# A change to a kernel

A Trainium2 kernel in raw Bass. Each change is traced through the code before it is run; then its result is given, and at the end why.

## The inputs

From the reference program:

~~~python
D_MODEL = 1024
BATCH = 1
SEQ = 512
DEPTH = 1
D_MIX = D_MODEL
D_LRU = D_MIX // 2
D_CONV = D_MIX - D_LRU
LRU_HEADS = 8
LRU_HEAD_DIM = D_LRU // LRU_HEADS
LRU_CONV_WIDTH = 4
LRU_C = 8.0
LRU_A_MIN = 0.9
LRU_A_MAX = 0.999
CONV_GROUPS = 8
CONV_GROUP_DIM = D_CONV // CONV_GROUPS
CONF_KERNEL = 31
PEER_HEADS = 8
PEER_N_KEYS = 128
PEER_N_EXPERTS = PEER_N_KEYS ** 2
PEER_D_QUERY = 256
PEER_HALF = PEER_D_QUERY // 2
PEER_TOPK = 16
PEER_BLOCK = 128
EPS = 1e-6
DEPTH_2 = 2
N_A_LAYERS = DEPTH_2 // 2
N_B_LAYERS = DEPTH_2 - N_A_LAYERS
MEM_TOKENS = 256
D_FF = 2816
HEAD_DIM = 64
MEM_HEADS = 4
MEM_WIDTH = MEM_HEADS * HEAD_DIM
MLSTM_HEADS = 4
MLSTM_HEAD_DIM = 192
MLSTM_WIDTH = MLSTM_HEADS * MLSTM_HEAD_DIM
MLSTM_CHUNK = 128
CONV_WIDTH = 4
DILATED_GROUPS = ((128, 1), (512, 4), (2048, 16))
HEADS_PER_GROUP = 4
N_DIL_HEADS = HEADS_PER_GROUP * len(DILATED_GROUPS)
DIL_WIDTH = N_DIL_HEADS * HEAD_DIM
A_IN_WIDTH = 4 * MLSTM_WIDTH + 2 * MLSTM_HEADS + MEM_WIDTH
def setup_inputs(seed=0):
    out = dict(first_inputs(seed))
    for name, value in second_inputs(seed + 1).items():
        if name != "x":
            out[name + "_2"] = value
    return out
def setup_inputs(seed=0):
    import zlib
    import numpy as np
    out = dict(_drawn_inputs(seed))
    spreads = {}
    factors = {'lru_b_rg': 6.167,
     'lru_b_ig': 5.49,
     'beta_lru': 3.066,
     'beta_conv': 2.846,
     'ffn1_norm_2': 4.884,
     'ffn2_norm_2': 5.554,
     'mix_norm_2': 4.38,
     'mem_norm_2': 8.0,
     'mem_q_norm_2': 8.0,
     'mem_k_norm_2': 8.0,
     'a_h_norm_2': 5.69,
     'b_q_norm_2': 8.0,
     'kv_norm_2': 8.0,
     'kv_k_norm_2': 8.0,
     'rel_bias_2': 3.005}
    for name, (base, spread) in spreads.items():
        noise = np.random.default_rng([zlib.crc32(name.encode()), seed]).standard_normal(out[name].shape)
        drawn = base * np.exp(spread * noise) if base else spread * noise
        out[name] = __import__('jax').numpy.asarray(drawn.astype(out[name].dtype))
    for name, factor in factors.items():
        out[name] = (out[name] * factor).astype(out[name].dtype)
    return out
~~~

## The kernel

This version passes the check below. Parts that the changes do not touch are left out, as marked.

~~~python
import itertools
from contextlib import ExitStack
import concourse.bass as bass
import numpy as np
from concourse import mybir
FP = mybir.dt.float32
FR = mybir.dt.float32r
BF = mybir.dt.bfloat16
U32 = mybir.dt.uint32
ALU = mybir.AluOpType
ACT = mybir.ActivationFunctionType
AX = mybir.AxisListType.X
P = 128
# ... lines 14 to 16 left out
TT = T // P
# ... lines 18 to 21 left out
CONF_TAPS, CONF_LEFT = 31, 15
HEADS, KEYS, TOPK = 8, 128, 16
HP = 2 * HEADS
# ... lines 25 to 27 left out
FC = FF // P
MEM_T, MEM_HEADS, HD = 256, 4, 64
LAYERS = 2
ATT_SCALE = HD ** -0.5
ML_HEADS, ML_HD = 4, 192
ML_W = ML_HEADS * ML_HD
ML_CHUNKS = ML_W // P
ML_TAPS = 4
DIL_HEADS, DIL_PER_GROUP = 12, 4
DIL_W = DIL_HEADS * HD
# ... lines 38 to 41 left out
SLOTS = 4
PANEL = DC * P
PARTS = 2
HALF = PANEL // 2
VEC = {}
def _vec_columns():
    at = 0
# ... lines 49 to 61 left out
class Machine:
    def __init__(self, nc, ctx):
# ... lines 64 to 68 left out
        self.w_hi = self.tensor("weight_high", PARTS, PANEL, dt=FR)
        self.w_lo = self.tensor("weight_low", PARTS, PANEL, dt=FR)
        self.sum = self.tensor("residual_squares", T)
# ... lines 72 to 75 left out
        self.bank = [self.banks[:, b, :] for b in range(8)]
# ... lines 77 to 79 left out
        self.high = self.sem("panels_high")
        self.low = self.sem("panels_low")
        self.used = self.sem("panels_used")
        self.half_high = self.sem("panels_half_high")
# ... lines 84 to 100 left out
    def v(self, name, column=0):
        at = VEC[name] + column
        return self.vec[:, at:at + 1]
class Space:
    def __init__(self, m, ctx, name, floats):
        self.m, self.floats, self.at = m, floats, 0
        m.spaces += 1
        self.region = m.tensor(f"{name}_space{m.spaces}", floats, ctx=ctx)
    def cut(self, at, *dims):
        n = int(np.prod(dims))
        assert at + n <= self.floats, (at, dims)
        flat = self.region[:, at:at + n]
# ... lines 113 to 117 left out
    def take(self, *dims):
        view = self.cut(self.at, *dims)
        self.at += int(np.prod(dims))
        return view
class Scratch:
    def __init__(self, space, at):
        self.space, self.at = space, at
    def cut(self, at, *dims):
        return self.space.cut(self.at + at, *dims)
class Count:
    def __init__(self, m, name, total):
        self.sem, self.base = m.sem(name), m.reached[name] if name in m.reached else 0
        m.reached[name] = self.base + total
class Order:
    def __init__(self, sem):
        self.sem, self.n = sem, 0
    def step(self, eng, ins):
        ins.then_inc(self.sem, 1)
        self.n += 1
# ... lines 137 to 142 stand in the diff
    return dram[bass.ds(j, 1), :, column:column + (width or PANEL)].rearrange("o p n -> p (o n)")
def load_panel(m, sp, p, s, source, width=PANEL):
    sp.wait_ge(m.low, low_count(p - SLOTS))
    sp.dma_start(m.ring[:, s, 0:width], source).then_inc(m.loaded[s], 16)
def split_high(m, act, p, s, width=PANEL):
    turn, k = p
    act.wait_ge(m.loaded[s], turn * 16 + 16)
    act.wait_ge(m.half_used, turn * SLOTS + used_count(k - PARTS))
    m.nc.scalar.activation(m.w_hi[:, s % PARTS, 0:HALF], m.ring[:, s, 0:HALF], ACT.Copy).then_inc(m.half_high, 1)
    act.wait_ge(m.used, turn * SLOTS + used_count(k - PARTS))
    m.nc.scalar.activation(m.w_hi[:, s % PARTS, HALF:width], m.ring[:, s, HALF:width], ACT.Copy).then_inc(m.high, 1)
def split_next(m, act, turn, s, width=PANEL):
    if s + 1 < SLOTS:
        split_high(m, act, (turn, s + 1), s + 1, width)
    else:
        split_high(m, act, (turn + 1, 0), 0, width)
def split_low(m, pool, n, widths=(PANEL,)):
    first = m.panels
    body = len(widths) * SLOTS if len(widths) > 1 else SLOTS
    with pool.Fori(0, n // body) as i:
        for k in range(body):
            s, width = k % SLOTS, widths[k % len(widths)]
            split_low_panel(m, pool, i * body + (first + k), s, width)
def split_low_panel(m, pool, p, s, width=PANEL):
    for ready, done, at in ((m.half_high, m.half_low, slice(0, HALF)), (m.high, m.low, slice(HALF, width))):
        pool.wait_ge(ready, p + 1)
        m.nc.gpsimd.tensor_tensor(m.w_lo[:, s % PARTS, at], m.ring[:, s, at], m.w_hi[:, s % PARTS, at].bitcast(FP),
# ... lines 170 to 185 stand in the diff
    return ins
def n_hi(m, tokens=slice(0, T)):
    return lambda c: m.n_hi[:, c, tokens]
def n_lo(m, tokens=slice(0, T)):
    return lambda c: m.n_lo[:, c, tokens]
def weight_panels(m, sp, dram, n, ahead):
    if n > SLOTS:
        with sp.Fori(1, n // SLOTS) as i:
# ... lines 194 to 197 left out
def panel_products(m, pe, n, tokens=slice(0, T), source=None):
    first, fill0 = m.panels, m.fills // SLOTS
    width = tokens.stop - tokens.start
    hi, lo = source or (n_hi(m, tokens), n_lo(m, tokens))
    with pe.Fori(0, n // SLOTS) as i:
        for s in range(SLOTS):
            pe.wait_ge(m.bank_free[s], i + (fill0 + 1))
            part_products(m, pe, i * SLOTS + low_count(first + s), m.bank[s][:, 0:width], s, DC, hi, lo, True, True)\
                .then_inc(m.used, 1)
def add_squares(m, dve, c):
    x = m.x[:, c, :]
    sq = m.sum if c == 0 else m.square[:, c % 2, :]
    m.vector_order.step(dve, m.nc.vector.tensor_tensor(sq[:, :] if c == 0 else sq, x, x, ALU.mult))
    if c:
        m.vector_order.step(dve, m.nc.vector.tensor_tensor(m.sum[:, :], m.sum[:, :], sq, ALU.add))
def start(m, io, ahead):
# ... lines 214 to 216 left out
    with nc.Block() as block:
        @block.sync
        def _(sp):
# ... lines 220 to 223 left out
            sp.sem_inc(m.low, SLOTS)
            sp.sem_inc(m.half_low, SLOTS)
# ... lines 226 to 235 left out
        def _(pe):
            pe.sem_inc(m.used, PARTS)
            pe.sem_inc(m.half_used, PARTS)
            pe.sem_inc(m.hidden, 2)
            for b in range(SLOTS):
                pe.sem_inc(m.bank_free[b], 1)
# ... lines 242 to 244 left out
def rms(m, src, dst, gain, chunks, width, scratch=None, residual=False):
# ... lines 246 to 251 left out
    high = Count(m, "norm_high", chunks)
    total = m.bank[7]
    with ExitStack() as ctx:
        space = scratch or Space(m, ctx, "norm", 10 * width)
        sq, out = space.cut(0, 4, width), space.cut(0, 8, width)
        root, inv = space.cut(8 * width, width), space.cut(9 * width, width)
        with nc.Block() as block:
            @block.scalar
            def _(act):
                for c in range(0 if residual else chunks):
                    if c >= 4:
                        act.wait_ge(summed.sem, summed.base + c - 3)
                    nc.scalar.activation(sq[:, c % 4, :], src(c), ACT.Square).then_inc(squared.sem, 1)
                act.wait_ge(summed.sem, summed.base + sums)
                nc.scalar.activation(root, total[:, 0:width], ACT.Sqrt, bias=m.eps,
                                     scale=1.0 / (chunks * P)).then_inc(rooted.sem, 1)
                if not callable(dst):
                    input_high(m, act, chunks, lambda c: out[:, c, :], dst, scaled, high)
                elif residual:
                    for c in range(chunks):
                        act.wait_ge(scaled.sem, scaled.base + c + 1)
                        nc.scalar.activation(out[:, c, :], src(c), ACT.Square).then_inc(high.sem, 1)
            @block.tensor
            def _(pe):
# ... lines 276 to 278 left out
                for c in range(0 if residual else chunks):
                    pe.wait_ge(squared.sem, squared.base + c + 1)
                    nc.tensor.matmul(total[:, 0:width], m.const[:, ONES:ONES + P], sq[:, c % 4, :],
                                     start=(c == 0), stop=(c == chunks - 1)).then_inc(summed.sem, 1)
# ... lines 283 to 287 left out
            def _(dve):
# ... lines 289 to 296 left out
                elif residual:
                    dve.wait_ge(high.sem, high.base + 2)
                    m.vector_order.step(dve, nc.vector.tensor_tensor(m.sum[:, :], out[:, 0, :], out[:, 1, :], ALU.add))
                    for c in range(2, chunks):
                        dve.wait_ge(high.sem, high.base + c + 1)
# ... lines 302 to 304 left out
def input_high(m, act, chunks, value, dst, scaled, high):
    for c in range(chunks):
        act.wait_ge(scaled.sem, scaled.base + c + 1)
        m.nc.scalar.activation(m.n_hi[:, dst + c, :], value(c), ACT.Copy).then_inc(high.sem, 1)
def input_low(m, eng, ops, chunks, value, dst, high):
    for c in chunks:
        eng.wait_ge(high.sem, high.base + c + 1)
# ... lines 312 to 334 left out
        self.m, self.gain, self.hi, self.lo = m, gain, hi, lo
        self.fresh = Count(m, "residual_fresh", DC)
        self.high = Count(m, "next_high", DC)
# ... lines 338 to 355 left out
    first, turn0 = m.panels, m.panels // SLOTS
# ... lines 357 to 392 left out
        space = Space(m, ctx, "hybrid", 29904)
# ... lines 394 to 397 left out
def hybrid_branches(m, io, space, ahead):
    nc = m.nc
    C4 = LRU_C4
    take = space.take
# ... lines 402 to 411 left out
    inv = take(2 * C4, T)
# ... lines 413 to 418 left out
    first = m.panels
# ... lines 420 to 431 left out
    V = m.v
    with nc.Block() as block:
# ... lines 434 to 466 left out
        def _(act):
# ... lines 468 to 480 left out
            for j in range(4 * C4):
# ... lines 482 to 484 left out
                bias = V("b_rg" if gate == 0 else "b_ig", way * C4 + c)
# ... lines 486 to 501 left out
        def _(dve):
# ... lines 503 to 522 left out
            for tap in range(LRU_TAPS):
                for c in range(C4):
                    src, w = x_pad[:, c, tap:tap + T], V("lru_w", tap * C4 + c)
# ... lines 526 to 561 left out
            for tap in range(CONF_TAPS):
                src, w = glu_pad[:, c, tap:tap + T], V("conf_w", c * CONF_TAPS + tap)
# ... lines 564 to 612 left out
GATHERED = 128
DENSE = T - GATHERED
COPIES = P // GATHERED
PICKS = HEADS * TOPK // COPIES
DENSE_TOKENS = slice(GATHERED, T)
ROUTE_PANELS = 56
SPREAD_PANELS = 24
LATE_PANELS = 16
PARKED = (ROUTE_PANELS + SPREAD_PANELS + LATE_PANELS) // EXPERT_GROUP
ROWS = 4
SPREAD_T = 64
GATE_PARTS = 3
def panels_ahead(dram, at=0, widths=(PANEL,) * SLOTS):
# ... lines 626 to 633 left out
def route(m, io, found):
    nc = m.nc
    first = m.panels
    u_first = first + HP
    U = ROUTE_PANELS
# ... lines 639 to 645 left out
    with ExitStack() as ctx:
        space = Space(m, ctx, "route", 26112 - SLOTS * GATHERED)
        take = space.take
# ... lines 649 to 655 left out
        top = take(HP, TOPK)
# ... lines 657 to 660 left out
        part = take(2, HEADS * TOPK).bitcast(U32)
# ... lines 662 to 766 left out
def spread_gates(m, io, found, picked):
    nc = m.nc
    first, turn0, fill0 = m.panels, m.panels // SLOTS, m.fills // SLOTS
    U0 = ROUTE_PANELS
    U = SPREAD_PANELS
# ... lines 772 to 774 left out
    PAIR = 2
# ... lines 776 to 784 left out
    turned = m.sem("spread_turned")
# ... lines 786 to 788 left out
    G = io["gates"].rearrange("g p t n -> p g t n")
    with ExitStack() as ctx:
        space = Space(m, ctx, "spread", 2 * KEYS * SPREAD_T + 2 * DENSE + SLOTS * DENSE + TT * HEADS + KEYS)
# ... lines 792 to 809 left out
        with nc.Block() as block:
            @block.vector
            def _(dve):
# ... lines 813 to 820 left out
                own = found[0:GATHERED, 0, :]
# ... lines 822 to 899 left out
                def turn(i, r):
                    act.wait_ge(gate_stored[r], i * 16 + 16)
                    for s in range(SLOTS):
                        activate(m, act, buffers, i * 2 + (turn0 + r), s, turn0 - U0 // SLOTS, activated, stored)
                        for b in range(BATCHES):
                            k = s * BATCHES + b
                            act.wait_ge(done, i * (2 * SLOTS * BATCHES) + (r * SLOTS * BATCHES + k + 2 * PAIR + 1))
                            out = stage[r][:, :, k * BATCH:(k + 1) * BATCH]
                            nc.scalar.activation(out.rearrange("p a t -> p t a"),
                                                 m.bank[4 + b][:, :].rearrange("p (t a) -> p t a", t=BATCH),
                                                 ACT.Copy).then_inc(evac, 1)
# ... lines 911 to 917 left out
                def turn(i, r):
                    for s in range(SLOTS):
                        k = r * SLOTS + s
                        load_panel(m, sp, i * (2 * SLOTS) + (first + SLOTS + k), s,
                                   panel(io["experts"], i * (2 * SLOTS) + (U0 + SLOTS + k)))
                        sp.wait_ge(activated, i * (2 * SLOTS) + (U0 + k + 1))
                        sp.dma_start(panel(io["parked"], i * (2 * SLOTS) + (U0 + k), DENSE), buffers[:, s, :])\
                          .then_inc(stored[s], 16)
                    sp.wait_ge(evac, i * (2 * SLOTS * BATCHES) + (r + 1) * SLOTS * BATCHES + BATCHES)
                    sp.dma_start(G[:, :, bass.ds(i * 2 + r, 1), :].rearrange("p g o n -> p (g o) n"),
                                 stage[r].rearrange("p (g j) t -> p g (j t)", g=EXPERT_GROUPS))\
                      .then_inc(gate_stored[r], 16)
# ... lines 930 to 968 left out
        self.turned = m.sem("picked_turned")
# ... lines 970 to 1007 left out
def parked_experts(m, io, picked):
    nc = m.nc
    E = EXPERT_GROUP
    U = LATE_PANELS
    U0 = ROUTE_PANELS + SPREAD_PANELS
    u_first, u_turn = m.panels, (m.panels - U0) // SLOTS
    first, turn0, fill0 = m.panels + U, (m.panels + U) // SLOTS, (m.fills + U) // SLOTS
    N = PARKED * E
# ... lines 1016 to 1018 left out
    H = E // 2
    product = m.sem("parked_products")
    high = m.sem("parked_high")
    gated = m.sem("parked_gated")
    with ExitStack() as ctx:
        space = Space(m, ctx, "parked", 2 * E * DENSE + (2 + SLOTS) * DENSE)
# ... lines 1025 to 1028 left out
        hi = [m.tensor(f"parked_high{h}", E, DENSE, dt=FR, ctx=ctx) for h in range(2)]
        lo = [m.tensor(f"parked_low{h}", E, DENSE, dt=FR, ctx=ctx) for h in range(2)]
# ... lines 1031 to 1046 left out
        with nc.Block() as block:
            @block.sync
            def _(sp):
                def fetch(g, half):
                    sp.wait_ge(gated, g * E + (E if half else H))
                    places = slice(half * H * SPREAD_T, (half + 1) * H * SPREAD_T)
# ... lines 1053 to 1059 left out
                def group(g, ahead):
# ... lines 1061 to 1096 left out
            def _(pe):
# ... lines 1098 to 1103 left out
                def group(g, h):
# ... lines 1105 to 1114 left out
            def _(dve):
                def add(g, c):
# ... lines 1117 to 1120 left out
                own = lambda part: part[:, :, 0:GATHERED].bitcast(FP).unsqueeze(2).to_broadcast([P, DC, COPIES, GATHERED])
# ... lines 1122 to 1153 left out
def experts(m, io, picked, ahead):
# ... lines 1155 to 1157 left out
    first, turn0, fill0 = m.panels, m.panels // SLOTS, m.fills // SLOTS
# ... lines 1159 to 1162 left out
    product = m.sem("expert_products")
    high = m.sem("expert_high")
    gated = m.sem("expert_gated")
    with ExitStack() as ctx:
        space = Space(m, ctx, "experts", E * DENSE + (SLOTS + 2) * DENSE)
# ... lines 1168 to 1170 left out
        hi = m.tensor("expert_high", E, DENSE, dt=FR, ctx=ctx)
        lo = m.tensor("expert_low", E, DENSE, dt=FR, ctx=ctx)
# ... lines 1173 to 1182 left out
        with nc.Block() as block:
# ... lines 1184 to 1209 left out
            def _(pe):
                def group(g, last):
# ... lines 1212 to 1265 left out
            def _(dve):
                def close(c):
                    next_input.split_low(dve, c)
                    dve.wait_ge(squared, c + 1)
                    for w, total in enumerate((m.sum[:, :], m.square[:, 0, :])):
                        part = squares[:, c % 2, w, :]
# ... lines 1272 to 1336 left out
        for bank, total in ((m.bank[6], m.sum[:, :]), (m.bank[7], m.square[:, 0, :])):
# ... lines 1338 to 1347 left out
        m, vec, order = self.m, self.m.nc.vector, self.m.vector_order
# ... lines 1349 to 1360 left out
def swiglu(m, gate_w, up_w, down_w, ahead, source, scale=RowScale, then=None, in_place=False):
    nc = m.nc
    run = m.panels
    first, turn0, fill0 = m.panels, m.panels // SLOTS, m.fills // SLOTS
# ... lines 1365 to 1368 left out
    product = Count(m, "hidden_product", 2 * FC)
    high = Count(m, "hidden_high", FC)
    ready = Count(m, "hidden_ready", FC)
# ... lines 1372 to 1374 left out
    INSIDE = DC if in_place else 0
    with ExitStack() as ctx:
        sg = m.square
        hi = m.tensor(f"hidden_high{run}", FC - INSIDE, T, dt=FR, ctx=ctx)
        lo = m.tensor(f"hidden_low{run}", FC - INSIDE, T, dt=FR, ctx=ctx)
        at = lambda t, f: t[:, bass.ds(f, 1), :].rearrange("p o t -> p (o t)")
        def place(f):
            return (m.n_hi[:, f, :], m.n_lo[:, f, :]) if f < INSIDE else (hi[:, f - INSIDE, :], lo[:, f - INSIDE, :])
        with nc.Block() as block:
            @block.sync
            def _(sp):
# ... lines 1386 to 1388 left out
                for k in range(DOWN):
                    c, part = divmod(k, 3)
# ... lines 1391 to 1406 left out
            def _(pe):
# ... lines 1408 to 1410 left out
                with pe.Fori(0, 2) as i:
                    for k in range(DOWN // 2):
                        b, part = divmod(k, 3)
# ... lines 1414 to 1439 left out
            def _(dve):
# ... lines 1441 to 1468 left out
                for c in range(DC):
# ... lines 1470 to 1478 left out
                    dve.sem_inc(m.bank_free[c % 4], 1)
# ... lines 1480 to 1483 left out
def head_rms(m, src, dst, gain, chunks, width, scratch):
# ... lines 1485 to 1491 left out
    with nc.Block() as block:
        @block.scalar
        def _(act):
# ... lines 1495 to 1498 left out
            for c in range(chunks):
                if c >= 4:
                    act.wait_ge(scaled.sem, scaled.base + c - 3)
                nc.scalar.activation(sq[:, c % 4, :], src(c), ACT.Square).then_inc(squared.sem, 1)
# ... lines 1503 to 1520 left out
def memory_keys_values(m, io, contexts):
    nc = m.nc
    kept = [Space(m, ctx, "memory", 4 * MEM_T) for ctx in reversed(contexts)][::-1]
    keys = [space.take(2, MEM_T) for space in kept]
    values = [space.take(2, MEM_T) for space in kept]
# ... lines 1526 to 1529 left out
    read = m.sem("memory_read")
    with ExitStack() as own:
        scratch = Space(m, own, "memory_norm", 10 * MEM_T)
        space = Space(m, own, "memory_inputs", (1 + LAYERS) * DC * MEM_T + LAYERS * DC * 2 * MEM_HEADS * HD)
# ... lines 1534 to 1544 left out
        inv = scratch.cut(9 * MEM_T, MEM_T)
        with nc.Block() as block:
            @block.vector
            def _(dve):
                for c in range(DC):
                    nc.vector.scalar_tensor_tensor(out=normed[1][:, c, :], in0=mem[:, c, :], scalar=m.v("mem_g", DC + c),
                                                   in1=inv, op0=ALU.mult, op1=ALU.mult).then_inc(again, 1)
            @block.tensor
            def _(pe):
                for i in range(LAYERS):
# ... lines 1555 to 1557 left out
                    for j in range(4):
                        if i:
                            pe.wait_ge(read, j + 1)
# ... lines 1561 to 1568 left out
            def _(act):
                for k in range(4 * LAYERS):
                    i, j = divmod(k, 4)
                    act.wait_ge(done, k + 1)
                    dst = keys[i][:, j, :] if j < 2 else values[i][:, j - 2, :]
                    nc.scalar.activation(dst, m.bank[4 + j][:, 0:MEM_T], ACT.Copy).then_inc(read, 1)
        head_rms(m, lambda c: keys[c // 2][:, c % 2, :], lambda c: keys[c // 2][:, c % 2, :],
                 lambda c: m.v("mem_k", c // 2), 2 * LAYERS, MEM_T, scratch)
    return list(zip(keys, values))
class Head:
    def __init__(self, q, k, value, span, bias, group, chunk, off):
        self.q, self.k, self.value, self.span = q, k, value, span
        self.bias, self.group, self.chunk, self.off = bias, group, chunk, off
def memory_heads(q, memory, first_group, first_chunk):
    keys, values = memory
    heads = []
    for h in range(MEM_HEADS):
        c, off = h // 2, HD * (h % 2)
        heads.append(Head(q=lambda t, c=c, off=off: q[off:off + HD, c, t * P:(t + 1) * P],
                          k=lambda a, b, c=c, off=off: keys[off:off + HD, c, a * P:b * P],
                          value=lambda s, h=h: values[:, s, h * HD:(h + 1) * HD],
# ... lines 1590 to 1629 stand in the diff
                    pe.wait_ge(v_read.sem, v_read.base + pair - 1)
                for j in range(lo, hi):
                    ins = nc.tensor.matmul(out, head.value(j), pt[:, g % 4, (j - lo) * P:(j - lo + 1) * P],
# ... lines 1633 to 1757 stand in the diff
def turn_values(m, pe, act, values_t, values, chunks, turned, read):
    for j in range(chunks):
        bank = m.bank[4 + j % 4]
        if pe:
            if j >= 4:
                pe.wait_ge(read, j - 3)
            for t in range(TT):
                ins = m.nc.tensor.transpose(bank[:, t * P:(t + 1) * P], values_t[:, j, t * P:(t + 1) * P],
                                            m.const[:, IDENT:IDENT + P])
            ins.then_inc(turned, 1)
        else:
            act.wait_ge(turned, j + 1)
            m.nc.scalar.activation(values[:, :, j * P:(j + 1) * P], bank[:, :].rearrange("p (t a) -> p t a", t=TT),
                                   ACT.Copy).then_inc(read, 1)
def mlstm_cell(m, io, memory, space, ahead):
    nc = m.nc
    take = space.take
    PAD = T + 4
    QK = 2 * ML_CHUNKS
    C = ML_CHUNKS
    IN = QK + 2 * C + 4
    pq = take(QK, PAD)
    out_gate = take(C, T)
    qm = take(2, T)
    values_at = space.at
    values = take(TT, ML_W)
    qk_at = space.at
# ... lines 1785 to 1791 left out
    dn = take(T)
    ccol = take(TT, ML_HEADS)
    cell = space.cut(0, C, T)
    first = m.panels
# ... lines 1796 to 1805 left out
    with nc.Block() as block:
# ... lines 1807 to 1815 left out
        def _(pe):
            scale.sums(pe)
            panel_products(m, pe, IN)
            pe.wait_ge(evac, QK + C)
            turn_values(m, pe, None, values_t, values, C, v_turned, v_read)
        @block.scalar
        def _(act):
# ... lines 1823 to 1839 left out
            nc.scalar.activation(l_row, l_row, ACT.Ln, bias=1.0).then_inc(lnf, 1)
# ... lines 1841 to 1844 left out
        def _(dve):
# ... lines 1846 to 1849 left out
            for j in range(IN):
# ... lines 1851 to 1863 left out
                dve.sem_inc(m.bank_free[j % 4], 1)
                dve.sem_inc(evac, 1)
                if j < QK:
                    for tap in range(ML_TAPS):
                        src, tapw = pq[:, j, tap:tap + T], m.v("a_conv", tap * QK + j)
# ... lines 1869 to 1883 left out
            vec.tensor_tensor(g_row, b_row, m_row, ALU.add).then_inc(sums, 1)
# ... lines 1885 to 1888 left out
    scores = m.sem("ml_scores_done")
    negated = m.sem("ml_negated")
    exps = m.sem("ml_exp_done")
# ... lines 1892 to 1899 left out
    with nc.Block() as block:
        @block.tensor
        def _(pe):
# ... lines 1903 to 1906 left out
            for h in range(ML_HEADS):
# ... lines 1908 to 1911 left out
                for sb in range(TT):
# ... lines 1913 to 1916 left out
                    ins.then_inc(scores, 1)
# ... lines 1918 to 1929 left out
        def _(act):
            act.wait_ge(cols, 1)
            m.scalar_order.step(act, nc.scalar.activation(ccol.rearrange("p s h -> p (s h)"), COLS[:, 0:TT * R], ACT.Copy))
            act.sem_inc(cols, 1)
            for h in range(ML_HEADS):
                act.wait_ge(negated, h + 1)
                for sb in range(TT):
                    bias = ccol[:, sb, h:h + 1]
# ... lines 1938 to 1940 left out
                    ins.then_inc(exps, 1)
                act.wait_ge(summed, h + 1)
                nc.scalar.activation(dn, DEN[:, :], ACT.Abs).then_inc(absd, 1)
        @block.vector
        def _(dve):
            order, vec = m.vector_order, nc.vector
            for h in range(ML_HEADS):
                dve.wait_ge(spread, h + 1)
                order.step(dve, vec.tensor_scalar(neg_m, NUM[0][:, :], -1.0, None, ALU.mult))
                vec.tensor_tensor(diag, neg_m.rearrange("p (s t) -> p s t", s=TT),
                                  mask.unsqueeze(1).to_broadcast([P, TT, P]), ALU.add).then_inc(negated, 1)
                for sb in range(TT):
                    n = T - sb * P
                    dve.wait_ge(exps, h * TT + sb + 1)
                    dve.wait_ge(scores, h * TT + sb + 1)
# ... lines 1956 to 1967 left out
    gated, high = Count(m, "ml_gated", C), Count(m, "ml_high", C)
    root = space.cut(qk_at, TT, T)
    tmp = space.cut(qk_at + TT * T, C, T)
    with nc.Block() as block:
        @block.scalar
        def _(act):
            for c in range(ML_CHUNKS):
                nc.scalar.activation(sq[:, c, :], cell[:, c, :], ACT.Square).then_inc(squared, 1)
            for h in range(ML_HEADS):
                act.wait_ge(total, h + 1)
                nc.scalar.activation(root[:, h, :], m.bank[h][:, :], ACT.Sqrt, bias=m.eps, scale=1.0 / ML_HD)\
                  .then_inc(rooted, 1)
            input_high(m, act, C, lambda c: tmp[:, c, :], 0, gated, high)
# ... lines 1981 to 1989 left out
        def _(dve):
            order, vec = m.vector_order, nc.vector
            for h in range(ML_HEADS):
                dve.wait_ge(rooted, h + 1)
                order.step(dve, vec.reciprocal(root[:, h, :], root[:, h, :]))
# ... lines 1995 to 1997 left out
                                                   scalar=m.vec[p0:p0 + n, g0:g0 + 1], in1=root[p0:p0 + n, h, :],
                                                   op0=ALU.mult, op1=ALU.mult)
            order.step(dve, ins)
            for c in range(C):
                vec.tensor_tensor(tmp[:, c, :], cell[:, c, :], out_gate[:, c, :], ALU.mult).then_inc(gated.sem, 1)
            input_low(m, dve, vec, range(1, C, 2), lambda c: tmp[:, c, :], 0, high)
        @block.gpsimd
        def _(pool):
# ... lines 2006 to 2012 stand in the diff
    N = 2 * K6
    first = m.panels
    keys, values = kept.take(K6, T), kept.take(TT, DIL_W)
    scale = RowScale(m)
    evac = m.sem("kv_evacuated")
    v_turned = m.sem("kv_values_turned")
    v_read = m.sem("kv_values_read")
    with ExitStack() as own:
        space = Space(m, own, "kv", 8 * T)
        values_t = space.cut(0, K6, T)
        with nc.Block() as block:
            @block.sync
            def _(sp):
                weight_panels(m, sp, io["w_kv"], N, ahead)
            @block.gpsimd
            def _(pool):
                split_low(m, pool, N)
            @block.tensor
            def _(pe):
                scale.sums(pe)
                panel_products(m, pe, N, source=source)
                pe.wait_ge(evac, N)
                turn_values(m, pe, None, values_t, values, K6, v_turned, v_read)
            @block.scalar
            def _(act):
                scale.root(act)
                for j in range(N):
# ... lines 2040 to 2044 left out
            def _(dve):
                dve.sem_inc(then.fresh.sem, DC)
                scale.inverse(dve)
                for j in range(N):
# ... lines 2049 to 2051 left out
                    dve.sem_inc(m.bank_free[j % 4], 1)
                    dve.sem_inc(evac, 1)
# ... lines 2054 to 2061 left out
        space = Space(m, ctx, "dilated", 22624)
        dilated_attention(m, io, shared, memory, space, panels_ahead(io["b_w_out"]))
def dilated_attention(m, io, shared, memory, space, ahead):
    nc = m.nc
    K6 = DIL_W // P
    keys, values = shared
    q = space.take(DC, T)
    bias = [space.take(2 * P if h < DIL_PER_GROUP else T) for h in range(DIL_HEADS)]
# ... lines 2070 to 2073 left out
    first = m.panels
# ... lines 2075 to 2081 left out
    with nc.Block() as block:
# ... lines 2083 to 2097 left out
        def _(act):
            for j in range(2):
                act.wait_ge(line_done, j + 1)
                nc.scalar.activation(line[0:DIL_HEADS, j * TOEP // 2:(j + 1) * TOEP // 2],
                                     m.bank[4 + j][0:DIL_HEADS, 0:TOEP // 2], ACT.Copy).then_inc(line_read, 1)
# ... lines 2103 to 2106 left out
        def _(dve):
            scale.inverse(dve)
            for j in range(DC):
                dve.wait_ge(m.used, used_count(first + j))
                nc.vector.tensor_tensor(q[:, j, :], m.bank[j % 4][:, :], m.sum[:, :], ALU.mult)\
                  .then_inc(m.bank_free[j % 4], 1)
        @block.gpsimd
        def _(pool):
            pool.wait_ge(line_read, 2)
            pool.dma_start(scratch, line[0:DIL_HEADS, :].unsqueeze(1).to_broadcast([DIL_HEADS, P, TOEP]))\
# ... lines 2117 to 2119 left out
            for h in range(DIL_HEADS):
                n = 2 * P if h < DIL_PER_GROUP else T
                pool.dma_start(bias[h], bass.AP(scratch.tensor, h * P * TOEP + P - 1 + T - n, [[TOEP - 1, P], [1, n]]))\
                    .then_inc(spread, 16)
            pool.wait_ge(spread, 16 * DIL_HEADS)
# ... lines 2125 to 2127 left out
    head_rms(m, lambda c: q[:, c, :], lambda c: q[:, c, :], gain, DC, T, Scratch(space, space.at))
    heads = []
    for h in range(DIL_HEADS):
        c, off, g = h // 2, HD * (h % 2), h // DIL_PER_GROUP
        span = (lambda t: (max(t - 1, 0), t + 1)) if g == 0 else (lambda t: (0, t + 1))
        heads.append(Head(
            q=lambda t, c=c, off=off: q[off:off + HD, c, t * P:(t + 1) * P],
            k=lambda a, b, c=c, off=off: keys[off:off + HD, c, a * P:b * P],
            value=lambda s, h=h: values[:, s, h * HD:(h + 1) * HD], span=span,
# ... lines 2137 to 2143 stand in the diff
    norm_x(m, "mix_g")
    hybrid_mixer(m, io, panels_ahead(io["w_q"]))
    norm_x(m, "ffn_g")
    product_key_experts(m, io, ahead)
def product_key_experts(m, io, ahead):
    with ExitStack() as kept:
        picked = Picked(m, kept)
        with ExitStack() as ctx:
# ... lines 2152 to 2154 left out
        picked.open_rows(m, kept)
# ... lines 2156 to 2161 left out
def other_input(m, ctx, name):
    hi = m.tensor(f"{name}_high", DC, T, dt=FR, ctx=ctx)
    lo = m.tensor(f"{name}_low", DC, T, dt=FR, ctx=ctx)
    return lambda c: hi[:, c, :], lambda c: lo[:, c, :]
# ... lines 2166 to 2168 left out
def second_block(m, io):
    feed_forward(m, io, 1, 0, panels_ahead(io["a_w_in"]), source=own_input(m), scale=NormedScale,
                 then=NextInput(m, next_gain(m, "mix2_g"), *own_input(m)))
    with ExitStack() as both:
        with ExitStack() as first:
            memory = memory_keys_values(m, io, (first, both))
# ... lines 2175 to 2181 left out
def dilated_half(m, io, memory):
    with ExitStack() as ctx:
        kept = Space(m, ctx, "shared", DIL_W // P * T + TT * DIL_W)
        with ExitStack() as inner:
# ... lines 2186 to 2189 left out
            shared = shared_keys_values(m, io, swiglu_ahead(io, 1, 1), kept, source,
# ... lines 2191 to 2242 left out
    for name, key in (("mix_g", "mix_norm_g"), ("ffn_g", "ffn_norm_g"), ("final_g", "final_norm_g"),
                      ("ffn1_g", "ffn1_norm_2"), ("ffn2_g", "ffn2_norm_2"), ("mix2_g", "mix_norm_2"),
                      ("mem_g", "mem_norm_2"), ("kv_g", "kv_norm_2"), ("lru_w", "lru_conv_w"),
                      ("lru_b", "lru_conv_b"), ("b_rg", "lru_b_rg"), ("b_ig", "lru_b_ig"),
                      ("lam", "lru_lambda"), ("conf_b", "conf_conv_b"), ("conf_g", "conf_norm_g"),
                      ("conf_nb", "conf_norm_b"), ("beta_lru", "beta_lru"), ("beta_conv", "beta_conv"),
# ... lines 2249 to 2251 left out
    for name, key in (("mem_q", "mem_q_norm_2"), ("mem_k", "mem_k_norm_2"), ("b_q", "b_q_norm_2"),
                      ("kv_k", "kv_k_norm_2")):
# ... lines 2254 to 2263 left out
        for gate, key in enumerate(("lru_w_rg", "lru_w_ig")):
# ... lines 2265 to 2298 left out
def build(nc, shapes):
# ... lines 2300 to 2303 left out
    io["gates"] = nc.dram_tensor("expert_gates", (EXPERT_GROUPS, P, DENSE // SPREAD_T, EXPERT_GROUP * SPREAD_T), FP).ap()
    io["parked"] = nc.dram_tensor("parked_activations", (PARKED * EXPERT_GROUP, P, DENSE), FP).ap()
# ... lines 2306 to 2316 left out
~~~

## The check

Each version is built for the chip and then run in the instruction-level simulator with its race detector on. The run must end, and the outputs must be finite and agree with the reference within bounds. A version can fail by a data race, a semaphore race, a deadlock, NaN or inf, wrong values, a read of memory that it has not written, or a refusal by the build. The simulator fills memory that was never written with NaN and refuses most reads of bytes that still belong to an earlier tile. The race detector takes semaphore waits and drains, with what follows from them, as order. Queue order serves between TensorE's matmuls and transposes, except in the row-tile case below; on another engine it does not order a compute instruction's write after an earlier compute instruction's read, whatever the distance. It also counts as data races, when nothing orders them, two engines on one PSUM bank and 32-partition quadrant, reads included; two matmuls from different row tiles of one tiling mode into one bank and quadrant; and two Pool instructions in which different Q7 cores both read or both write the same 16 partitions, the cores being counted from each operand's start partition. A wait on an engine's compute instruction covers its earlier compute instructions. Most reads of SBUF or PSUM bytes last written under another tensor's name are refused, padding included.

## Change 1, to the kernel above

~~~diff
--- before.py
+++ after.py
@@ -137,6 +137,8 @@
         eng.wait_ge(self.sem, self.n)
 def low_count(p):
     return p + 1 + SLOTS
+def high_count(at):
+    return at - SLOTS
 def used_count(p):
     return p + 1 + PARTS
 def panel(dram, j, width=None, column=0):
@@ -170,16 +172,20 @@
                                   ALU.subtract).then_inc(done, 1)
 def part_products(m, pe, at, out, s, chunks, hi, lo, first, last, ready=None):
     half = HALF // P
+    pe.wait_ge(m.half_high, high_count(at))
+    for c in range(chunks):
+        if c == half:
+            pe.wait_ge(m.high, high_count(at))
+        if ready:
+            ready(c)
+        w_hi = m.w_hi[:, s % PARTS, c * P:(c + 1) * P]
+        m.nc.tensor.matmul(out, w_hi, hi(c), start=(first and c == 0), stop=False)
+        m.nc.tensor.matmul(out, w_hi, lo(c), start=False, stop=False)
     pe.wait_ge(m.half_low, at)
     for c in range(chunks):
         if c == half:
             pe.wait_ge(m.low, at)
-        if ready:
-            ready(c)
-        w_hi = m.w_hi[:, s % PARTS, c * P:(c + 1) * P]
         w_lo = m.w_lo[:, s % PARTS, c * P:(c + 1) * P]
-        m.nc.tensor.matmul(out, w_hi, hi(c), start=(first and c == 0), stop=False)
-        m.nc.tensor.matmul(out, w_hi, lo(c), start=False, stop=False)
         ins = m.nc.tensor.matmul(out, w_lo, hi(c), start=False, stop=(last and c == chunks - 1))
         if c == half - 1:
             ins.then_inc(m.half_used, 1)
@@ -1590,40 +1596,56 @@
                           span=lambda t: (0, MEM_T // P), bias=None, group=first_group + h,
                           chunk=first_chunk + c, off=off))
     return heads
-def attention(m, heads, groups, space):
+def attention(m, heads, space, bunches):
     nc = m.nc
     H = len(heads)
-    wide = lambda t: [(heads[h].span(t)[1] - heads[h].span(t)[0]) * P for h in range(H)]
-    widest = lambda t: max(range(t % 2, TT, 2), key=lambda u: sum(wide(u)))
-    places = [[0] + list(itertools.accumulate(wide(widest(t)))) for t in range(TT)]
-    kept = [space.take(places[w][-1]) for w in range(2)]
+    units = [(t, bunch) for t in range(TT) for bunch in bunches]
+    U = len(units)
+    at = [0] + list(itertools.accumulate(len(bunch) for _, bunch in units))
+    N = at[U]
+    wide = lambda t, h: (heads[h].span(t)[1] - heads[h].span(t)[0]) * P
+    sequence = [(t, h) for t, bunch in units for h in bunch]
+    kept = []
+    for w in range(2):
+        place = {}
+        for h in range(H):
+            place[h] = space.take(max(wide(t, h) for t in range(w, TT, 2)))
+        kept.append(place)
     pt = space.take(4, T)
-    top, negtop = space.take(2, H), space.take(2, groups)
-    den, inv = space.take(2, H), space.take(2, groups)
-    N = TT * H
+    W = max(len(bunch) for bunch in bunches)
+    top, negtop = space.take(4, W), space.take(4, W)
+    den, inv = space.take(4, W), space.take(4, W)
     s_done = Count(m, "att_scores_done", N)
     s_read = Count(m, "att_scores_read", N)
-    top_ready = Count(m, "att_top_ready", TT)
-    exp_done = Count(m, "att_exp_done", TT)
+    top_ready = Count(m, "att_top_ready", U)
+    exp_done = Count(m, "att_exp_done", U)
     p_ready = Count(m, "att_weights_ready", N)
     turned = Count(m, "att_weights_turned", N)
     pt_ready = Count(m, "att_turned_read", N)
     v_done = Count(m, "att_values_done", N // 2)
     v_high = Count(m, "att_values_high", N // 2)
     v_read = Count(m, "att_values_read", N // 2)
-    members = [[h for h in range(H) if heads[h].group == g] for g in range(groups)]
-    shared = [g for g in range(groups) if len(members[g]) > 1]
-    for g in shared:
-        assert members[g] == [g + len(shared) * i for i in range(len(members[g]))]
-    def scores(t, h):
-        return kept[t % 2][:, places[t][h]:places[t][h] + wide(t)[h]]
+    def own(bunch):
+        return len({heads[h].group for h in bunch})
+    for bunch in bunches:
+        assert len(bunch) % 2 == 0 and len(bunch) % own(bunch) == 0
+        assert [heads[h].group for h in bunch] == [heads[bunch[k % own(bunch)]].group for k in range(len(bunch))]
+    def scores(g):
+        t, h = sequence[g]
+        return kept[t % 2][h][:, 0:wide(t, h)]
+    def members(i):
+        return range(at[i], at[i + 1]) if 0 <= i < U else range(0)
+    def beside(i, j):
+        a, b = members(i), members(j)
+        for k in range(max(len(a), len(b))):
+            yield a[k] if k < len(a) else None, b[k] if k < len(b) else None
     with nc.Block() as block:
         @block.tensor
         def _(pe):
-            def product(t, h):
-                head, g = heads[h], t * H + h
+            def product(g):
+                t, h = sequence[g]
+                head, pair = heads[h], g // 2
                 lo, hi = head.span(t)
-                pair = g // 2
                 out = m.bank[6 + pair % 2][head.off:head.off + HD, 0:P]
                 pe.wait_ge(pt_ready.sem, pt_ready.base + g + 1)
                 if head.off == 0 and pair >= 2:
@@ -1633,125 +1655,114 @@
                                            start=(j == lo), stop=(j == hi - 1))
                 if head.off:
                     ins.then_inc(v_done.sem, 1)
-            def score(t, h):
-                head, g = heads[h], t * H + h
-                lo, hi = head.span(t)
+            def score(g):
+                t, h = sequence[g]
                 if g >= 4:
                     pe.wait_ge(s_read.sem, s_read.base + g - 3)
-                nc.tensor.matmul(m.bank[g % 4][:, 0:(hi - lo) * P], head.q(t), head.k(lo, hi),
+                nc.tensor.matmul(m.bank[g % 4][:, 0:wide(t, h)], heads[h].q(t), heads[h].k(*heads[h].span(t)),
                                  start=True, stop=True).then_inc(s_done.sem, 1)
-            def turn(t, h):
-                g = t * H + h
+            def turn(g):
                 pe.wait_ge(p_ready.sem, p_ready.base + g + 1)
                 if g >= 2:
                     pe.wait_ge(pt_ready.sem, pt_ready.base + g - 1)
-                row = scores(t, h)
-                for j in range(wide(t)[h] // P):
+                row = scores(g)
+                for j in range(wide(*sequence[g]) // P):
                     ins = nc.tensor.transpose(m.bank[4 + g % 2][:, j * P:(j + 1) * P], row[:, j * P:(j + 1) * P],
                                               m.const[:, IDENT:IDENT + P])
                 ins.then_inc(turned.sem, 1)
-                if h:
-                    product(t, h - 1)
-                if h == H - 1:
-                    product(t, h)
-            for h in range(H):
-                score(0, h)
-            for t in range(TT + 1):
-                for h in range(H):
-                    if t >= 1:
-                        turn(t - 1, h)
-                    if t + 1 < TT:
-                        score(t + 1, h)
+            for i in range(-1, U + 2):
+                for new, old in beside(i + 1, i - 2):
+                    if old is not None:
+                        turn(old)
+                    if new is not None:
+                        score(new)
+                    if old:
+                        product(old - 1)
+            product(N - 1)
         @block.vector
         def _(dve):
             order = m.vector_order
-            G, S = len(shared), len(members[0])
-            def read(t, h):
-                head, g = heads[h], t * H + h
-                src = m.bank[g % 4][:, 0:wide(t)[h]]
+            def read(g):
+                t, h = sequence[g]
+                src = m.bank[g % 4][:, 0:wide(t, h)]
                 dve.wait_ge(s_done.sem, s_done.base + g + 1)
                 if t >= 2:
                     dve.wait_ge(turned.sem, turned.base + g - 2 * H + 1)
-                if head.bias is None:
-                    ins = nc.vector.tensor_scalar(scores(t, h), src, ATT_SCALE, None, ALU.mult)
+                if heads[h].bias is None:
+                    ins = nc.vector.tensor_scalar(scores(g), src, ATT_SCALE, None, ALU.mult)
                 else:
-                    ins = nc.vector.scalar_tensor_tensor(out=scores(t, h), in0=src, scalar=ATT_SCALE, in1=head.bias(t),
+                    ins = nc.vector.scalar_tensor_tensor(out=scores(g), in0=src, scalar=ATT_SCALE, in1=heads[h].bias(t),
                                                          op0=ALU.mult, op1=ALU.add)
                 ins.then_inc(s_read.sem, 1)
-            def tops(t):
-                tp, ng = top[:, t % 2, :], negtop[:, t % 2, :]
-                dve.wait_ge(s_read.sem, s_read.base + (t + 1) * H)
-                for h in range(H):
-                    ins = nc.vector.reduce_max(tp[:, h:h + 1], scores(t, h), AX)
+            def tops(i):
+                tp, ng = top[:, i % 4, :], negtop[:, i % 4, :]
+                bunch = units[i][1]
+                n, G = len(bunch), own(bunch)
+                dve.wait_ge(s_read.sem, s_read.base + at[i + 1])
+                for k in range(n):
+                    ins = nc.vector.reduce_max(tp[:, k:k + 1], scores(at[i] + k), AX)
                 order.step(dve, ins)
-                if G:
-                    for i in range(1, S):
-                        order.step(dve, nc.vector.tensor_tensor(tp[:, 0:G], tp[:, 0:G], tp[:, i * G:(i + 1) * G], ALU.max))
-                    nc.vector.tensor_scalar(ng[:, 0:G], tp[:, 0:G], -1.0, None, ALU.mult)
-                order.step(dve, nc.vector.tensor_scalar(ng[:, G:groups], tp[:, H - groups + G:H], -1.0, None, ALU.mult))
-                dve.sem_inc(top_ready.sem, 1)
-            def weigh(t):
-                dn, iv = den[:, t % 2, :], inv[:, t % 2, :]
-                dve.wait_ge(exp_done.sem, exp_done.base + t + 1)
-                if G:
-                    for i in range(1, S):
-                        order.step(dve, nc.vector.tensor_tensor(dn[:, 0:G], dn[:, 0:G], dn[:, i * G:(i + 1) * G], ALU.add))
-                    nc.vector.reciprocal(iv[:, 0:G], dn[:, 0:G])
-                order.step(dve, nc.vector.reciprocal(iv[:, G:groups], dn[:, H - groups + G:H]))
-                for h in range(H):
-                    w, g = scores(t, h), heads[h].group
-                    nc.vector.tensor_scalar(w, w, iv[:, g:g + 1], None, ALU.mult).then_inc(p_ready.sem, 1)
-            def low(t, h):
-                pair = (t * H + h) // 2
+                for k in range(G, n, G):
+                    order.step(dve, nc.vector.tensor_tensor(tp[:, 0:G], tp[:, 0:G], tp[:, k:k + G], ALU.max))
+                nc.vector.tensor_scalar(ng[:, 0:G], tp[:, 0:G], -1.0, None, ALU.mult).then_inc(top_ready.sem, 1)
+            def weigh(i):
+                dn, iv = den[:, i % 4, :], inv[:, i % 4, :]
+                bunch = units[i][1]
+                n, G = len(bunch), own(bunch)
+                dve.wait_ge(exp_done.sem, exp_done.base + i + 1)
+                for k in range(G, n, G):
+                    order.step(dve, nc.vector.tensor_tensor(dn[:, 0:G], dn[:, 0:G], dn[:, k:k + G], ALU.add))
+                order.step(dve, nc.vector.reciprocal(iv[:, 0:G], dn[:, 0:G]))
+                for k in range(n):
+                    w = scores(at[i] + k)
+                    nc.vector.tensor_scalar(w, w, iv[:, k % G:k % G + 1], None, ALU.mult).then_inc(p_ready.sem, 1)
+            def low(pair):
+                t, h = sequence[2 * pair]
                 place = slice(t * P, (t + 1) * P)
                 dve.wait_ge(v_high.sem, v_high.base + pair + 1)
                 nc.vector.tensor_tensor(m.n_lo[:, heads[h].chunk, place], m.bank[6 + pair % 2][:, 0:P],
                                         m.n_hi[:, heads[h].chunk, place].bitcast(FP), ALU.subtract)\
                   .then_inc(v_read.sem, 1)
-            for h in range(H):
-                read(0, h)
-            tops(0)
-            for t in range(TT + 1):
-                for h in range(H):
-                    if t + 1 < TT:
-                        read(t + 1, h)
-                    if t >= 1 and h % 2 and h > 1:
-                        low(t - 1, h - 2)
-                if t >= 1:
-                    low(t - 1, H - 1)
-                if t + 1 < TT:
-                    tops(t + 1)
-                if t < TT:
-                    weigh(t)
+            for i in range(-1, U + 2):
+                if 0 <= i - 1 < U:
+                    weigh(i - 1)
+                for new, old in beside(i + 1, i - 2):
+                    if new is not None:
+                        read(new)
+                    if old and old % 2 and old > 1:
+                        low(old // 2 - 1)
+                if i + 1 < U:
+                    tops(i + 1)
+            low(N // 2 - 1)
         @block.scalar
         def _(act):
-            def exps(t):
-                act.wait_ge(top_ready.sem, top_ready.base + t + 1)
-                for h in range(H):
-                    w, g = scores(t, h), heads[h].group
-                    ins = nc.scalar.activation(w, w, ACT.Exp, bias=negtop[:, t % 2, g:g + 1],
-                                               accum_out=den[:, t % 2, h:h + 1])
-                ins.then_inc(exp_done.sem, 1)
-            def values(t, h):
-                pair = (t * H + h) // 2
+            def exp(i, g):
+                k = g - at[i]
+                if k == 0:
+                    act.wait_ge(top_ready.sem, top_ready.base + i + 1)
+                w, G = scores(g), own(units[i][1])
+                ins = nc.scalar.activation(w, w, ACT.Exp, bias=negtop[:, i % 4, k % G:k % G + 1],
+                                           accum_out=den[:, i % 4, k:k + 1])
+                if g + 1 == at[i + 1]:
+                    ins.then_inc(exp_done.sem, 1)
+            def copy(g):
+                n = wide(*sequence[g])
+                act.wait_ge(turned.sem, turned.base + g + 1)
+                nc.scalar.activation(pt[:, g % 4, 0:n], m.bank[4 + g % 2][:, 0:n], ACT.Copy).then_inc(pt_ready.sem, 1)
+            def values(pair):
+                t, h = sequence[2 * pair]
                 act.wait_ge(v_done.sem, v_done.base + pair + 1)
                 nc.scalar.activation(m.n_hi[:, heads[h].chunk, t * P:(t + 1) * P], m.bank[6 + pair % 2][:, 0:P],
                                      ACT.Copy).then_inc(v_high.sem, 1)
-            exps(0)
-            for t in range(TT + 1):
-                for h in range(H):
-                    if t >= 1:
-                        g = (t - 1) * H + h
-                        act.wait_ge(turned.sem, turned.base + g + 1)
-                        n = wide(t - 1)[h]
-                        nc.scalar.activation(pt[:, g % 4, 0:n], m.bank[4 + g % 2][:, 0:n], ACT.Copy)\
-                          .then_inc(pt_ready.sem, 1)
-                        if h % 2 and h > 1:
-                            values(t - 1, h - 2)
-                if t >= 1:
-                    values(t - 1, H - 1)
-                if t + 1 < TT:
-                    exps(t + 1)
+            for i in range(-1, U + 2):
+                for new, old in beside(i, i - 2):
+                    if old is not None:
+                        copy(old)
+                    if new is not None:
+                        exp(i, new)
+                    if old and old % 2 and old > 1:
+                        values(old // 2 - 1)
+            values(N // 2 - 1)
 SECOND_SEL, SECOND_MASK = 0, ML_HEADS * P
 SECOND_HOT = SECOND_MASK + P
 SECOND_COLUMNS = SECOND_HOT + TOEP
@@ -2006,7 +2017,7 @@
             input_low(m, pool, nc.gpsimd, range(0, C, 2), lambda c: tmp[:, c, :], 0, high)
     head_rms(m, lambda c: qm[:, c, :], lambda c: qm[:, c, :], lambda c: m.v("mem_q", 0), 2, T, space)
     space.at = values_at
-    attention(m, memory_heads(qm, memory, 0, C), MEM_HEADS, space)
+    attention(m, memory_heads(qm, memory, 0, C), space, [list(range(MEM_HEADS))])
 def shared_keys_values(m, io, ahead, kept, source, then):
     nc = m.nc
     K6 = DIL_W // P
@@ -2137,7 +2148,10 @@
             bias=lambda t, h=h, span=span: bias[h][:, (span(t)[0] - t - 1) * P:],
             group=h % DIL_PER_GROUP, chunk=c, off=off))
     heads += memory_heads(q[:, K6:DC, :], memory, DIL_PER_GROUP, K6)
-    attention(m, heads, DIL_PER_GROUP + MEM_HEADS, space)
+    half = DIL_PER_GROUP // 2
+    bunches = [[g * DIL_PER_GROUP + part * half + k for g in range(DIL_HEADS // DIL_PER_GROUP) for k in range(half)]
+               for part in range(2)] + [list(range(DIL_HEADS, DIL_HEADS + MEM_HEADS))]
+    attention(m, heads, space, bunches)
 def swiglu_ahead(io, which, layer):
     return [(panel(io[f"ffn{which}_{('gate', 'up')[s % 2]}"], layer * FC + s // 2), PANEL) for s in range(SLOTS)]
 def first_block(m, io, ahead):
~~~

### Trace

1. The diff, hunk by hunk.
 - `high_count(at)` is added and returns `at - SLOTS`.
 - `part_products` is split into two loops. The `w_hi` matmuls now wait on `m.half_high`/`m.high`; the `w_lo` matmuls still wait on `m.half_low`/`m.low`. `ready(c)` moves to the first loop.
 - `attention` is regrouped into `units` of (t, bunch). Buffers: `kept`, `pt`, `top`, `negtop`, `den`, `inv`. Semaphores: the `att_*` counts, with `top_ready` and `exp_done` now totalling U.
 - TensorE, VectorE and ScalarE programs are reordered over i from -1 to U+1. Banks 0-3 hold scores, 4-5 transposes, 6-7 values.
 - The mLSTM caller passes one bunch `[0,1,2,3]`; the dilated caller passes three bunches.

2. `part_products`, count. For panel p, `at` is `low_count(p) = p + 1 + SLOTS`, and `start` primes `m.low` and `m.half_low` with SLOTS. The high side is unprimed as far as the printed lines show, and `split_low_panel` waits `pool.wait_ge(ready, p + 1)` on both high semaphores. `at - SLOTS = p + 1` is the same count. For p=0, `at`=5 and the wait is 1, which is right.

3. `part_products`, reuse of `w_hi` and `w_lo`. Could ScalarE overwrite `w_hi` half 0 while the new first loop still reads it? `half_used` is incremented on the `w_lo` matmul at c = 3, which follows all `w_hi` matmuls in program order. The Trainium skill's TensorE page states that matmuls start and complete in program order, so the increment covers them. Half 0 of `w_lo` of panel p+2 is written after `half_high`(p+2), which waits `half_used` of panel p, so that too is ordered.

4. `part_products`, progress. TensorE now needs `high`(p) before it gives `half_used`(p). `high`(p) waits `used`(p-2), already behind it on TensorE, and `half_high`(p+2) comes after `high`(p) on ScalarE. No cycle. `start` is still only on the first matmul at c = 0 and `stop` only on the last `w_lo` one. The bodies of `ready` are left out; it is called for the same c values in the same order.

5. Attention space, dilated. `q` takes 8·512 = 4096 and `bias` 4·256 + 8·512 = 5120. `kept[0]`: 4·256 + 8·384 + 4·256 = 5120. `kept[1]`: 4·256 + 8·512 + 4·256 = 6144. `pt` is 2048. The four small tensors were 2·(2·16 + 2·8) = 96 floats and are now 4·(4·6) = 96. The sum of these is 22624, exactly the space, unchanged from before. In the mLSTM the small tensors go from 32 to 64 floats. From `values_at` attention needs 2048+2048+64 = 4160, while `values` (3072) plus `root` and `tmp` (5120 from `qk_at`) already reach 8192. Both fit.

6. Attention, grouping and pairs. Bunch 0 is [0,1,4,5,8,9] with groups 0,1,0,1,0,1, so G=2; bunch 1 is alike with groups 2,3; bunch 2 is [12..15] with G=4. The asserts hold. Every pair g, g+1 is an even and an odd head of one chunk, with offsets 0 and 64, so banks 6 and 7 receive both halves of one chunk. The totals agree: 12 `tops` against U=12 and 64 scores against N=64.

7. Attention, PSUM reuse. `score(g)` waits `s_read` ≥ g-3 for bank g%4. `turn(g)` waits `pt_ready` ≥ g-1 for bank 4+g%2. `product` waits `v_read` ≥ pair-1 for its bank. Each wait names the last reader of that bank, so these are ordered.

8. Attention, overwriting scores. `read` has `dve.wait_ge(turned.sem, turned.base + g - 2 * H + 1)` for t ≥ 2. In the new order g-2H is still the same head two token blocks earlier, since every t holds H entries. The wait protects the right bytes. The question is whether the pipeline reaches that transpose in time: unit u is read on VectorE at i = u-1, while unit v is transposed on TensorE at i = v+2. With three bunches the earlier unit is u-6, transposed at i = u-4, well before. With one bunch it is u-2, transposed at i = u, which is one iteration later than the read.

9. Run the mLSTM call: H=4, U=4, N=16, bases taken as 0. Unit 0 is g 0-3, unit 1 is 4-7, unit 2 is 8-11, unit 3 is 12-15. Start with VectorE.
 - i=-1: reads 0-3, `tops(0)`.
 - i=0: reads 4-7, `tops(1)`.
 - i=1: `weigh(0)` after `exp_done` ≥ 1, giving `p_ready` = 4. Then `read(8)` needs `turned` ≥ 1, `read(9)` ≥ 2, `read(10)` ≥ 3, `read(11)` ≥ 4. Only afterwards comes `tops(2)`, which raises `top_ready` to 3.

10. TensorE in the same call.
 - i=-1, 0, 1: scores 0-11. Scores 8-11 need `s_read` 5 to 8, which reads 4-7 supply.
 - i=2: `beside(3, 0)` yields (12,0), (13,1), (14,2), (15,3).
 - old=0: `turn(0)` gives `turned`=1; `score(12)` needs `s_read` ≥ 9, met by `read(8)`; old is 0, so no product.
 - old=1: `turn(1)` gives `turned`=2; `score(13)` needs 10, met by `read(9)`; `product(0)` needs `pt_ready` ≥ 1.
 - old=2: `turn(2)` needs `pt_ready` ≥ 1 and gives `turned`=3; `score(14)` needs 11, met by `read(10)`; `product(1)` needs `pt_ready` ≥ 2.
 - old=3: `turn(3)`, which would give `turned`=4, stands behind `product(1)` and itself waits `pt_ready` ≥ 2.

11. ScalarE in the same call.
 - i=0: `exp` 0-3 after `top_ready` ≥ 1. i=1: `exp` 4-7 after `top_ready` ≥ 2.
 - i=2: `beside(2, 0)` yields (8,0) first. `copy(0)` runs after `turned` ≥ 1 and gives `pt_ready`=1. Then `exp(2, 8)` has k = 0 and executes `act.wait_ge(top_ready.sem, top_ready.base + i + 1)`, that is `top_ready` ≥ 3.
 - `copy(1)` belongs to the next pair and comes only after this wait.

12. Could another increment break the knot? ScalarE holds at `top_ready` ≥ 3. Only `tops(2)` supplies it, behind `s_read` ≥ 12 and thus behind `read(11)`. That read waits `turned` ≥ 4, which only `turn(3)` supplies. `turn(3)` is behind `product(1)`, which waits `pt_ready` ≥ 2, which only `copy(1)` supplies, and ScalarE has `copy(1)` after the wait it is stuck on. All the increments named are single, and none is primed in the printed lines. A non-zero base shifts both sides alike. The three engines stop with `turned`=3, `pt_ready`=1, `top_ready`=2. The cycle does not depend on timing.

13. The old order did not meet this: it issued all of `exps(t + 1)` after the copies of block t-1, so no copy stood behind a wait for the next `tops`. Interleaving `copy` with `exp` puts `copy(1)` behind `top_ready`.

14. Dilated call: the first read with t ≥ 2 is unit 6, waiting on transposes of unit 0 done in TensorE iteration 2, while the read is in VectorE iteration 5. The distance closes that case.

15. Weighing: panel counts, bank reuse and space close. The one-bunch memory attention in the mLSTM forms a cycle on every schedule, and nothing earlier in the printed lines fails. The forecast is a hang in that attention.

Verdict before the run: it deadlocks (chance of passing: 3 in 100).

### Result

The version deadlocked.

~~~text
DeadlockException: Deadlock detected!
simulate(): machine quiescent with 36 timeline(s) still parked — deadlock:
  core 0 I-13958: parked on SemWait { wait: SyncWait { sync_type: semaphore, id: 239, ant_name: Some("att_turned_read"), wait_mode: sem_ge_imm, wait_value: Some(2), wait_reg: None }, receive_overhead_ns: 29 }
  core 0 I-14112: parked on SemWait { wait: SyncWait { sync_type: semaphore, id: 238, ant_name: Some("att_weights_turned"), wait_mode: sem_ge_imm, wait_value: Some(4), wait_reg: None }, receive_overhead_ns: 7 }
[cut]
~~~

## Trying a fix

Step 12 found it: `att_turned_read` at 2 is `product(1)`, and `att_weights_turned` at 4 is `read(11)`. A repair must put the awaited transposes in an iteration before the read. Reordering ScalarE alone leaves `read(14)` against `low(0)`; two bunches per token block suffice.

~~~diff
--- before.py
+++ after.py
@@ -2018,5 +2018,5 @@
     head_rms(m, lambda c: qm[:, c, :], lambda c: qm[:, c, :], lambda c: m.v("mem_q", 0), 2, T, space)
     space.at = values_at
-    attention(m, memory_heads(qm, memory, 0, C), space, [list(range(MEM_HEADS))])
+    attention(m, memory_heads(qm, memory, 0, C), space, [[0, 1], [2, 3]])
 def shared_keys_values(m, io, ahead, kept, source, then):
     nc = m.nc
~~~

With U=8, unit u is read in iteration u-1 and overwrites unit u-4, transposed in iteration u-2; every other wait points to an earlier step or to the same one. Each bunch is one chunk pair with two groups, so the asserts hold. N stays 16, head order is unchanged, and the small tensors shrink to 32 floats. The dilated call keeps its six-unit distance. The main risk is a fault in `part_products` callers or later phases that the hang hid. Chance of passing: 85 in 100.

The patched version passed the check.

The run confirms that two bunches end the hang, and the outputs agree with the reference; the patched version was not run on a chip. The patch cures the fault. The memory heads of the mLSTM give up their single bunch: `tops` and `exp` hand over two heads at a time. `attention` itself still accepts one bunch and would need an assert. That reordering ScalarE alone falls short rests on the code, not on a run. The sentence before the run that a repair must put the transposes in an iteration before the read is too strict: the version before change 1 had `read(t + 1, h)` and `turn(t - 1, h)` in one iteration and passed.

## Why change 1 failed

The rule that decides the case is that engines which wait on one another's later increments never proceed. It comes from the code: with one bunch a buffer's refill stood one iteration before the transposes that release it, and those transposes needed `copy(1)`, which ScalarE issues only after a `top_ready` wait that the refill itself holds up.

The original ran all copies of block t-1 before `exps(t + 1)`, so none of them stood behind the `top_ready` wait of block t+1.

The Trainium skill's page on debugging hangs lists an unsatisfiable set of waits as a cause, so a chip would hang too (not run).

The trace in hindsight. The forecast was right. Step 8 found the place, a read one iteration ahead of the transposes it waits on, and steps 9 to 12 closed the cycle. Their `top_ready`=2 is not among the printed lines. Step 13 names the interleaving in ScalarE, but the one-iteration gap of step 8 is what the patched version closes.

The dilated sum of 22624 in step 5 recounts correctly.

Step 2 leaned on left-out lines for the high semaphores being unprimed, and step 4 on unseen `ready` bodies. The patched version keeps that `part_products`, so the simulator accepts it. The same holds for the bank reuse of step 7 and the dilated call of step 14.

To carry over. When a change interleaves several pipeline stages inside each engine's loop, run the caller with the fewest units: compare the iteration in which a buffer is refilled with the one that releases it, and follow each wait across all engines.
